# A change to a kernel

A Trainium2 kernel in raw Bass for eight cores. Each change is traced through the code before it is run; then its result is given, and at the end why.

## The inputs

From the reference program:

~~~python
D_MODEL = 1024
BATCH = 4
SEQ = 4096
DEPTH = 1
N_META = 16
CONV_WIDTH = D_MODEL
CONV_KERNEL = 31
POOL_WIDTH = D_MODEL
POOL_WINDOWS = (2, 4, 8, 16)
N_POOL_GROUPS = len(POOL_WINDOWS)
POOL_GROUP_DIM = POOL_WIDTH // N_POOL_GROUPS
N_BRANCHES = 2
D_FF = int(math.ceil(8 * D_MODEL / 3 / 256) * 256)
D_IN = 2 * CONV_WIDTH + POOL_WIDTH + N_BRANCHES * D_MODEL
RMS_EPS = 1e-6
LN_EPS = 1e-5
kernel_name = "hybrid_conv_pool_gated_encoder_block"
def setup_inputs(seed: int = 0) -> dict:
    key = jax.random.key(seed)
    ks = jax.random.split(key, 24)
    f32 = jnp.float32
    L, D = DEPTH, D_MODEL
    def nrm(k, shape, fan_in):
        return jax.random.normal(k, shape, f32) * (fan_in ** -0.5)
    def gain(k, shape):
        return 1.0 + 0.05 * jax.random.normal(k, shape, f32)
    return {
        "x": jax.random.normal(ks[0], (BATCH, SEQ, D), f32),
        "meta_tokens": jax.random.normal(ks[1], (N_META, D), f32),
        "g_mix": gain(ks[2], (L, D)),
        "w_in": nrm(ks[3], (L, D, D_IN), D),
        "b_gate": 0.02 * jax.random.normal(ks[4], (L, N_BRANCHES * D), f32),
        "w_dw": nrm(ks[5], (L, CONV_KERNEL, CONV_WIDTH), CONV_KERNEL),
        "b_dw": 0.02 * jax.random.normal(ks[6], (L, CONV_WIDTH), f32),
        "ln_g": gain(ks[7], (L, CONV_WIDTH)),
        "ln_b": 0.02 * jax.random.normal(ks[8], (L, CONV_WIDTH), f32),
        "w_conv_out": nrm(ks[9], (L, CONV_WIDTH, D), CONV_WIDTH),
        "w_pool": nrm(ks[10], (L, N_POOL_GROUPS, POOL_GROUP_DIM, POOL_GROUP_DIM), POOL_GROUP_DIM),
        "pool_scale": gain(ks[11], (L, POOL_WIDTH)),
        "w_pool_out": nrm(ks[12], (L, POOL_WIDTH, D), POOL_WIDTH),
        "w_o": nrm(ks[13], (L, D, D), D),
        "g_ffn": gain(ks[14], (L, D)),
        "w_ffn_gate": nrm(ks[15], (L, D, D_FF), D),
        "w_ffn_up": nrm(ks[16], (L, D, D_FF), D),
        "w_ffn_down": nrm(ks[17], (L, D_FF, D), D_FF),
        "g_final": gain(ks[18], (D,)),
    }
~~~

## The kernel

This version passes the check below.

~~~python
import collections
import numpy as np
import concourse.bass as bass
import concourse.mybir as mybir
from concourse.bass_utils import run_bass_kernel_spmd
F32 = mybir.dt.float32
BF16 = mybir.dt.bfloat16
ALU = mybir.AluOpType
AF = mybir.ActivationFunctionType
D = 1024
KC = 8
SEQ = 4096
BATCH = 4
NMETA = 16
DFF = 2816
NFC = DFF // 128
NCORES = 8
TOK = 2048
TT = 512
NB = TOK // TT
HALO = 16
PH = 4
NPC = 5
PW = 416
EXT = NPC * PW
HE = EXT // PH
HP = PW // PH
NG = 16
KW = 31
WINS = (2, 4, 8, 16)
RMS_EPS = 1e-6
LN_EPS = 1e-5
NSLOT = 9
PIECES = ((0, 256), (256, 256), (512, 256), (768, 416), (1184, 448), (1632, 448))
START = """q00 q01 q03 q02 a00 a01 a02 a03 S0 q11 n00 q10 n01 a10 q12 q13 a11 a12 t00 a13 t02 S1 t01 q23 n10 t03
q21 q22 n11 t04 q20 t12 a21 a20 t15 t05 a22 a23 t10 S2 q33 q30 q31 t11 q32 n20 t13 n21 a30 t14 t16 t06 t21 t22 t23
t26 a31 a32 t07 a33 S3 q43 t24 q42 q40 n30 n31 q41 a40 a41 q53 t25 q51 t17 t27 t20 t30 a42 t31 t32 a43 q52 t33 S4
a51 q50 n40 n41 a50 t34 t35 t36 t37 a52 a53 t40 t41 t42 S5 t43 t44 n51 n50 w0 t45 t46 t47 t50 t51 t52 t53 t54 t55
t56 t57"""
NX = len(PIECES)
RW = TT + 5
HALVES = ((0, 1024), (1024, 1024))
S_W = 1040
GRAN = 32
QSTRIDE = 1 << 22
PSUM_BASE = 1 << 21
(PC_BGA, PC_BGB, PC_PSC, PC_GMIX, PC_GFFN, PC_GFIN) = range(0, 48, 8)
PC_BDW, PC_LNG, PC_LNB = 48, 80, 112
PC_COLS = 144
class Prod:
    def __init__(self, sem):
        self.sem = sem
        self.count = 0
class Rec(Prod):
    def __init__(self, name, sem, is_pe=False):
        super().__init__(sem)
        self.name = name
        self.is_pe = is_pe
        self.ops = []
        self.waited = {}
class Sched:
    def __init__(self):
        self.bases = {}
        self.lw = {}
        self.rd = {}
        self.gcache = {}
    def gran(self, ap):
        name = ap.tensor.name
        if name not in self.bases:
            return ()
        key = (name, ap.offset, tuple(ap.ap), str(ap.dtype))
        g = self.gcache.get(key)
        if g is not None:
            return g
        base, row = self.bases[name]
        esz = mybir.dt.size(ap.dtype)
        prow, pcnt = [int(v) for v in list(ap.ap)[0]]
        p0 = (int(ap.offset) * esz) // row
        off = (int(ap.offset) * esz) % row
        pstep = max(1, prow * esz // row)
        quads = range(p0 // 32, (p0 + (pcnt - 1) * pstep) // 32 + 1)
        dims = [(int(s), int(c)) for (s, c) in list(ap.ap)[1:]] or [(1, 1)]
        ls, lc = dims[-1]
        span = ((lc - 1) * abs(ls) + 1) * esz
        offs = [off]
        for (s, c) in dims[:-1]:
            if s == 0 or c == 1:
                continue
            offs = [o + i * s * esz for o in offs for i in range(c)]
        gs = set()
        for o in offs:
            lo = (base + o) // GRAN
            hi = (base + o + span - 1) // GRAN + 1
            for q in quads:
                gs.update(range(lo + q * QSTRIDE, hi + q * QSTRIDE))
        g = frozenset(gs)
        self.gcache[key] = g
        return g
    def _deps(self, rg, wg, prod, val):
        deps = {}
        def upd(p, v):
            if deps.get(p, 0) < v:
                deps[p] = v
        lw, rd = self.lw, self.rd
        for g in rg:
            w = lw.get(g)
            if w is not None:
                upd(*w)
        for g in wg:
            w = lw.get(g)
            if w is not None:
                upd(*w)
            r = rd.get(g)
            if r:
                for p, v in r.items():
                    upd(p, v)
        for g in rg:
            r = rd.get(g)
            if r is None:
                rd[g] = {prod: val}
            else:
                r[prod] = val
        for g in wg:
            lw[g] = (prod, val)
            rd[g] = None
        return deps
    def _waits(self, rec, deps):
        for p, v in deps.items():
            if p is rec:
                if rec.is_pe:
                    continue
                assert v <= rec.count, "self-dependency on unsignaled op"
            if rec.waited.get(p, 0) >= v:
                continue
            rec.waited[p] = v
            rec.ops.append(("wait", p.sem, v))
    def _sets(self, reads, writes, xr, xw):
        rg = set(xr)
        for a in reads:
            rg.update(self.gran(a))
        wg = set(xw)
        for a in writes:
            wg.update(self.gran(a))
        return rg, wg
    def op(self, rec, fn, reads, writes, signal=True):
        rg, wg = self._sets(reads, writes, (), ())
        deps = self._deps(rg, wg, rec, rec.count + 1)
        self._waits(rec, deps)
        rec.ops.append(("ins", fn, signal))
        if signal:
            rec.count += 1
    def dma(self, rec, dsem, out_ap, in_ap, xr=(), xw=(), val=None):
        rg, wg = self._sets([in_ap], [out_ap], xr, xw)
        if val is None:
            val = dsem.count + 16
        deps = self._deps(rg, wg, dsem, val)
        if deps.get(dsem) == val:
            del deps[dsem]
        self._waits(rec, deps)
        rec.ops.append(("dma", out_ap, in_ap, dsem.sem))
        dsem.count += 16
    def wait_prod(self, rec, prod, val=None):
        val = prod.count if val is None else val
        if val > 0 and rec.waited.get(prod, 0) < val:
            rec.waited[prod] = val
            rec.ops.append(("wait", prod.sem, val))
def replay(e, rec):
    for o in rec.ops:
        if o[0] == "wait":
            e.wait_ge(o[1], o[2])
        elif o[0] == "ins":
            r = o[1](e)
            if o[2]:
                r.then_inc(rec.sem, 1)
        else:
            e.dma_start(out=o[1], in_=o[2]).then_inc(o[3], 16)
def build_nc():
    nc = bass.Bass("TRN2", target_bir_lowering=False)
    S = Sched()
    def din(name, shape, dt=F32):
        return nc.dram_tensor(name, list(shape), dt, kind="ExternalInput")
    xp_d = din("xp", [128, KC * EXT])
    xr_d = din("xr", [NB, 128, KC * TT])
    w_in = din("w_in", [40, 128, 1024])
    w_co = din("w_conv_out", [8, 128, 1024])
    w_pl = din("w_pool", [4, 128, 512])
    w_po = din("w_pool_out", [8, 128, 1024])
    w_o = din("w_o", [8, 128, 1024])
    w_fg = din("w_ffn_gate", [NFC, 128, 1024])
    w_fu = din("w_ffn_up", [NFC, 128, 1024])
    w_fd = din("w_ffn_down", [8, 128, NFC * 128])
    pc_d = din("pc", [128, PC_COLS])
    ic_d = din("invc", [128, 32])
    cw_d = din("cw", [NG, 128, 768])
    pm_d = din("pmask", [128, 128])
    out_d = nc.dram_tensor("out", [NB, 128, KC * TT], F32, kind="ExternalOutput")
    h1_d = nc.dram_tensor("h1d", [NB, 128, KC * TT], F32, kind="Internal")
    a_d = nc.dram_tensor("ad", [KC, 128, PH, HE], BF16, kind="Internal")
    base0 = (nc.sbuf_base + 63) // 64 * 64
    top = nc.sbuf_top
    cur = [base0]
    uid = [0]
    def at(name, shape, dt, off):
        uid[0] += 1
        t = nc.alloc_sbuf_tensor_at(f"{name}", list(shape), dt, offset=off)
        row = int(np.prod(shape[1:])) * mybir.dt.size(dt)
        assert off + row <= top, (name, off + row, top)
        S.bases[t.name] = (off, row)
        return t
    def reserve(nbytes):
        off = cur[0]
        cur[0] += (nbytes + 63) // 64 * 64
        assert cur[0] <= top, (cur[0], top)
        return off
    def alloc(name, shape, dt):
        return at(name, shape, dt, reserve(int(np.prod(shape[1:])) * mybir.dt.size(dt)))
    pc = alloc("pc_s", [128, PC_COLS], F32)
    ones = alloc("ones_s", [128, 128], F32)
    invc = alloc("invc_s", [128, 32], F32)
    eps = alloc("eps_s", [128, 2], F32)
    tmp8 = alloc("tmp8", [128, 8], F32)
    hb = alloc("hb", [128, 16], F32)
    oA = reserve(KC * EXT * 2)
    oB = reserve(KC * EXT * 4)
    oM = reserve(KC * TOK * 2)
    oW = reserve(16896)
    oS = reserve(NSLOT * 2048)
    NZT = 21
    oZ = reserve(NZT * 2048)
    uT = at("uT", [128, KC, PH, HE], BF16, oA)
    psb = [at(f"psb{c}", [128, EXT], F32, oB + c * EXT * 4) for c in range(KC)]
    sqx = at("sqx", [128, KC, EXT], F32, oB)
    mT = at("mT", [128, KC, PH, TT], BF16, oM)
    slot = [at(f"wslot{i}", [128, 1024], BF16, oS + i * 2048) for i in range(NSLOT)]
    slotf = [at(f"wslotf{i}", [128, 512], F32, oS + i * 2048) for i in range(NSLOT)]
    dcell = [at(f"d{c}", [128, 2, 4, 256], F32, oB + c * EXT * 4) for c in range(KC)]
    cell = [at(f"cell{c}", [128, 2, 4, 2, 256], BF16, oB + c * EXT * 4) for c in range(KC)]
    actT = [[cell[c][:, b // 2, 2 * (b % 2):2 * (b % 2) + 2, 1, :] for b in range(NB)] for c in range(KC)]
    mrg = [[cell[c][:, b // 2, 2 * (b % 2):2 * (b % 2) + 2, 0, :] for b in range(NB)] for c in range(KC)]
    def dpair(g):
        return dcell[g // 2][:, :, 2 * (g % 2):2 * (g % 2) + 2, :].rearrange("p h g x -> p h (g x)")
    def dpart(g, h):
        return dcell[g // 2][:, h, 2 * (g % 2):2 * (g % 2) + 2, :]
    acc_s = at("acc_s", [128, 2, 2, 256], F32, oW)
    acc_q = at("acc_q", [128, 2, 2, 256], F32, oW + 4096)
    cw = [at(f"cw{i}", [128, 2, 3, 4, 32], BF16, oW + 12288 + i * 1536) for i in range(3)]
    weff = at("weff", [128, KC, 1024], BF16, oW)
    xoffs = [oM, oM + 256 * 32, oM + 512 * 32, oZ, oZ + 416 * 32, oW]
    xb = [at(f"xb{i}", [128, KC, n], F32, o) for i, ((_, n), o) in enumerate(zip(PIECES, xoffs))]
    z = oZ
    RB = 16 * HE
    rep = [at(f"rep{i}", [128, 8, HE], BF16, o) for i, o in
           enumerate((z, z + RB, oB + 6 * EXT * 4, oB + 7 * EXT * 4, z + 24064, z + 32384))]
    z += 2 * RB
    dsq = [at("dsq0", [128, 2, 2, 256], F32, z), at("dsq1", [128, 2, 2, 256], F32, oW + 8192)]
    z += 4096
    sg = [at(f"sg{i}", [128, PW], F32, z + i * PW * 4) for i in range(2)]
    z += 2 * PW * 4
    aT = [at(f"aT{i}", [128, PH, HE], BF16, z + i * EXT * 2) for i in range(2)]
    z += 2 * EXT * 2
    s1 = at("s1", [128, S_W], F32, z)
    s2 = at("s2", [128, S_W], F32, z + S_W * 4)
    z += 2 * S_W * 4
    cw.append(at("cw3", [128, 2, 3, 4, 32], BF16, z))
    z += 1536
    pmask = at("pmask_s", [128, 128], F32, z)
    z += 512
    assert z <= oZ + NZT * 2048, (z - oZ, NZT * 2048)
    zt = [at(f"zt{i}", [128, TT], F32, oZ + i * 2048) for i in range(NZT)]
    h1b = [at("h1b0", [128, KC, TT], F32, oM), at("h1b1", [128, KC, TT], F32, oM + 16384),
           at("h1b2", [128, KC, TT], F32, oZ + 16384), at("h1b3", [128, KC, TT], F32, oW)]
    sq1 = [at(f"sq1_{i}", [128, TT], F32, oZ + i * 2048) for i in range(3)]
    ac1 = [at(f"ac1_{i}", [128, TT], F32, oZ + 6144 + i * 2048) for i in range(2)]
    sgf = [at(f"sgf{i}", [128, TT], F32, oZ + 10240 + i * 2048) for i in range(3)]
    vT = at("vT", [128, KC, TOK], BF16, oA)
    foff = [oM + i * 4096 for i in range(8)] + [oW + i * 4096 for i in range(4)] + \
           [oB + i * 4096 for i in range(10)]
    fT = [at(f"fT{j}", [128, TOK], BF16, foff[j]) for j in range(NFC)]
    FDB = NFC * 128 * 2
    fdoff = [oB + 40960 + i * FDB for i in range(4)] + [oZ + 16384 + i * FDB for i in range(4)]
    assert fdoff[3] + FDB <= oM and fdoff[7] + FDB <= oZ + NZT * 2048 + 2048
    wfd = [at(f"wfd{c}", [128, NFC, 128], BF16, fdoff[c]) for c in range(KC)]
    h2b = [at("h2b0", [128, KC, TT], F32, oA), at("h2b1", [128, KC, TT], F32, oA + 16384),
           at("h2b2", [128, KC, TT], F32, oS)]
    psum = []
    for i in range(8):
        t = nc.alloc_psum_tensor(f"ps{i}", [128, 512], F32)
        S.bases[t.name] = (PSUM_BASE * GRAN + i * 2048, 2048)
        psum.append(t)
    ring = [0]
    def nb():
        b = ring[0]
        ring[0] = (b + 1) % 6
        return psum[b]
    def sem(name):
        return nc.alloc_semaphore(name)
    PE = Rec("pe", sem("s_pe"), is_pe=True)
    ACT = Rec("act", sem("s_act"))
    DVE = Rec("dve", sem("s_dve"))
    POOL = Rec("pool", sem("s_pool"))
    SP = Rec("sp", sem("s_sp"))
    def dsem(name):
        return Prod(sem(name))
    cst = dsem("d_const")
    pcs = dsem("d_pc")
    cw_sem = [dsem(f"d_cw{i}") for i in range(4)]
    pms = dsem("d_pmask")
    slot_sem = [dsem(f"d_slot{i}") for i in range(NSLOT)]
    x_sem = [dsem(f"d_x{i}") for i in range(NX)]
    rep_sem = [dsem(f"d_rep{i}") for i in range(6)]
    ad_sem = [dsem(f"d_ad{i}") for i in range(4)]
    rg_sem = [dsem(f"d_rg{i}") for i in range(2 * KC)]
    h1_sem = [dsem(f"d_h1{i}") for i in range(NB)]
    sp_sem = [dsem(f"d_sp{i}") for i in range(NB)]
    fd_sem = [dsem(f"d_fd{i}") for i in range(KC)]
    h2_sem = [dsem(f"d_h2{i}") for i in range(3)]
    out_sem = dsem("d_out")
    def mm(out, lhsT, rhs, start, stop, signal=None):
        S.op(PE, lambda e: e.matmul(out, lhsT=lhsT, rhs=rhs, start=start, stop=stop),
             [lhsT, rhs], [out], signal=stop if signal is None else signal)
    def act(out, in_, func, bias=None, scale=1.0):
        kw = {}
        reads = [in_]
        if bias is not None:
            kw["bias"] = bias
            reads.append(bias)
        if not isinstance(scale, float):
            reads.append(scale)
        S.op(ACT, lambda e: e.activation(out=out, in_=in_, func=func, scale=scale, **kw), reads, [out])
    def tt(eng, out, a, b, op):
        S.op(eng, lambda e: e.tensor_tensor(out=out, in0=a, in1=b, op=op), [a, b], [out])
    def ts(eng, out, a, s, op):
        S.op(eng, lambda e: e.tensor_scalar(out=out, in0=a, scalar1=s, scalar2=None, op0=op),
             [a] + ([] if isinstance(s, float) else [s]), [out])
    def cp(eng, out, a):
        S.op(eng, lambda e: e.tensor_copy(out=out, in_=a), [a], [out])
    def ts2(eng, out, a, s, s2_, op0, op1):
        S.op(eng, lambda e: e.tensor_scalar(out=out, in0=a, scalar1=s, scalar2=s2_, op0=op0, op1=op1), [a, s], [out])
    def stt(eng, out, a, s, b, op0, op1):
        S.op(eng, lambda e: e.scalar_tensor_tensor(out=out, in0=a, scalar=s, in1=b, op0=op0, op1=op1),
             [a, b] + ([] if isinstance(s, float) else [s]), [out])
    def pcc(col, c):
        return pc[:, col + c:col + c + 1]
    wl = []
    for c in range(KC):
        wl.append((f"pool{c}", w_in.ap()[16 + c], False))
    for c in range(KC):
        wl.append((f"val{c}", w_in.ap()[c], False))
        wl.append((f"gate{c}", w_in.ap()[8 + c], False))
    def wl_gate(n, c):
        wl.append((f"g{n}{c}", w_in.ap()[(24 if n == "A" else 32) + c], False))
    def wl_po(n):
        wl.append((f"po{n}", w_po.ap()[n], False))
    wl_gate("A", 0)
    wl_gate("A", 1)
    wl_gate("B", 0)
    for g in range(4):
        wl.append((f"wpl{g}", w_pl.ap()[g], True))
    wl_po(0)
    wl_po(1)
    wl_gate("B", 1)
    for n in range(2, KC):
        wl_po(n)
    def wl_co(c):
        wl.append((f"co{c}", w_co.ap()[c], False))
    wl_gate("A", 2)
    wl_co(0)
    wl_gate("B", 2)
    wl_co(1)
    for c in range(3, KC):
        wl_gate("A", c)
        wl_gate("B", c)
        wl_co(c - 1)
    wl_co(7)
    for c in range(KC):
        wl.append((f"wo{c}", w_o.ap()[c], False))
    for j in range(NFC):
        wl.append((f"fg{j}", w_fg.ap()[j], False))
        wl.append((f"fu{j}", w_fu.ap()[j], False))
    free = collections.deque(range(NSLOT))
    wnext = [0]
    whome = {}
    def load_one():
        name, src, raw = wl[wnext[0]]
        wnext[0] += 1
        s = free.popleft()
        whome[name] = s
        dst = slotf[s][:] if raw else slot[s][:]
        S.dma(POOL, slot_sem[s], dst, src)
    def prefetch():
        while free and wnext[0] < len(wl):
            load_one()
    def w(name, k=None, n0=None, n1=None):
        s = whome[name]
        if k is None:
            return slot[s][:, n0:n1]
        return slot[s][:, k * 128:(k + 1) * 128]
    def release(*names):
        for n in names:
            free.append(whome.pop(n))
        prefetch()
    bg = collections.deque()
    def pump(n):
        for _ in range(n):
            if bg:
                bg.popleft()()
    def pump_until(done, key):
        while key not in done:
            bg.popleft()()
    def x_load(p):
        o, n = PIECES[p]
        S.dma(SP if p == 0 else POOL, x_sem[p], xb[p][:].rearrange("p k t -> p (k t)"), xp_d.ap()[:, KC * o:KC * (o + n)])
    x_load(0)
    S.dma(SP, pcs, pc[:], pc_d.ap())
    S.dma(SP, cst, invc[:], ic_d.ap())
    for p in range(NX):
        if p:
            x_load(p)
        if p < 4:
            load_one()
            load_one()
    prefetch()
    S.op(DVE, lambda e: e.memset(ones[:], 1.0 / D), [], [ones[:]])
    S.op(DVE, lambda e: e.memset(eps[:, 0:1], RMS_EPS), [], [eps[:, 0:1]])
    S.op(DVE, lambda e: e.memset(eps[:, 1:2], LN_EPS), [], [eps[:, 1:2]])
    e_rms, e_ln = eps[:, 0:1], eps[:, 1:2]
    act(tmp8[:, 0:1], e_rms, AF.Ln, bias=e_rms)
    def par(ap):
        return ap.rearrange("p (e x) -> p e x", e=PH)
    def alt(ap):
        return ap.rearrange("p (x e) -> p e x", e=PH)
    def two(ap):
        return ap.rearrange("p (f x) -> p f x", f=2)
    def square(p, h):
        o, n = PIECES[p]
        dst, x = sqx[:, 2 * h:2 * h + 2, o:o + n], xb[p][:, 2 * h:2 * h + 2, :]
        if p == 0 and h >= 2:
            tt(DVE, dst, x, x, ALU.mult)
        else:
            act(dst, x, AF.Square)
    def add_squares(p, i):
        o, n = PIECES[p]
        a_, b_, w_ = ((0, 2, 2), (4, 6, 2), (0, 4, 2), (0, 1, 1))[i]
        dst = sqx[:, a_:a_ + w_, o:o + n]
        tt(DVE, dst, dst, sqx[:, b_:b_ + w_, o:o + n], ALU.add)
    def s1_stat(p):
        o, n = PIECES[p]
        st = psum[6][:, 0:n]
        mm(st, ones[:], sqx[:, 0, o:o + n], True, True)
        act(st, st, AF.Ln, bias=e_rms)
        act(psum[7][:, 0:n], st, AF.Exp, scale=-0.5)
    def s1_norm(p, h):
        o, n = PIECES[p]
        for k in range(4 * h, 4 * h + 4):
            stt(DVE, uT[:, k, :, o // PH:(o + n) // PH], par(xb[p][:, k, :]), pcc(PC_GMIX, k), par(psum[7][:, 0:n]),
                ALU.mult, ALU.mult)
    def pool_tile(p, c):
        o, n = PIECES[p]
        b = nb()
        for k in range(KC):
            mm(par(b[:, 0:n]), w(f"pool{c}", k), uT[:, k, :, o // PH:(o + n) // PH], k == 0, k == KC - 1)
        act(alt(psb[c][:, o:o + n]), par(b[:, 0:n]), AF.Copy)
        if p == NX - 1:
            release(f"pool{c}")
    win_done = set()
    def windows(c, ti):
        g = c // 2
        wd = WINS[g]
        out = []
        t0, n = HALVES[ti]
        lo = t0 + HALO - wd // 2
        width = n + wd - 1
        step, tgl = 1, 0
        src = psb[c][:, lo:lo + width]
        m = mT[:, c, :, t0 // PH:(t0 + n) // PH]
        own = alt(psb[c][:, HALO + t0:HALO + t0 + n])
        if wd == 2:
            out.append(lambda: (tt(DVE, m, alt(src[:, 0:n]), own, ALU.subtract),
                                win_done.add(c) if ti else None))
            return out
        while step < wd:
            nw = width - step
            dst = (s1, s2)[tgl][:, 0:nw]
            out.append(lambda dst=dst, a=src[:, 0:nw], b=src[:, step:step + nw]:
                       tt(DVE, dst, a, b, ALU.add))
            src, width = dst, nw
            step *= 2
            tgl ^= 1
        assert width == n
        def fin(src=src):
            stt(DVE, m, alt(src), 1.0 / wd, own, ALU.mult, ALU.subtract)
            if ti:
                tt(DVE, tmp8[:], src[:, n - 8:n], invc[:, g * 8:(g + 1) * 8], ALU.mult)
                tt(DVE, mT[:, c, :, TOK // PH - 8 // PH:TOK // PH], alt(tmp8[:]),
                   alt(psb[c][:, HALO + TOK - 8:HALO + TOK]), ALU.subtract)
                win_done.add(c)
        out.append(fin)
        return out
    for t in START.split():
        k, p, i = t[0], int(t[1]), int(t[2:] or 0)
        if k == "q":
            square(p, i)
        elif k == "a":
            add_squares(p, i)
        elif k == "S":
            s1_stat(p)
        elif k == "n":
            s1_norm(p, i)
        elif k == "t":
            pool_tile(p, i)
            pump(1)
        else:
            for c in (6, 7):
                bg.extend(windows(c, 0))
    S.dma(SP, pms, pmask[:], pm_d.ap())
    ts(DVE, hb[:], pc[:, PC_BGA:PC_BGA + 16], 0.5, ALU.mult)
    for c in (6, 7):
        bg.extend(windows(c, 1))
    for c in range(6):
        for h in range(2):
            bg.extend(windows(c, h))
    def load_cw(g):
        S.dma(POOL, cw_sem[g % 4], cw[g % 4][:].rearrange("p i q j m -> p (i q j m)"), cw_d.ap()[g])
    def vg(c):
        for p in range(NPC):
            sl = slice(p * HP, (p + 1) * HP)
            bv, bg_ = nb(), nb()
            for k in range(KC):
                mm(par(bg_[:, 0:PW]), w(f"gate{c}", k), uT[:, k, :, sl], k == 0, k == KC - 1)
            for k in range(KC):
                mm(par(bv[:, 0:PW]), w(f"val{c}", k), uT[:, k, :, sl], k == 0, k == KC - 1)
            s_ = sg[p % 2][:]
            act(s_, bg_[:, 0:PW], AF.Sigmoid)
            tt(DVE, aT[c % 2][:, :, sl], par(bv[:, 0:PW]), par(s_), ALU.mult)
            if p == 2:
                a_out(c, 0, 3 * HP)
            pump(1)
        a_out(c, 3 * HP, HE)
        release(f"gate{c}", f"val{c}")
    def a_out(c, lo, hi):
        h = 0 if lo == 0 else 1
        S.dma(POOL, ad_sem[2 * (c % 2) + h], a_d.ap()[c][:, :, lo:hi], aT[c % 2][:, :, lo:hi], xw=[("ad", c, h)])
    def rix(g):
        return g % 2 + (4 if g // 2 == KC - 1 else 2 * (g // 2 % 2))
    def im2col(c):
        if c == 1:
            pump_until(win_done, 6)
            pump_until(win_done, 7)
        for h in range(2):
            S.wait_prod(SP, ad_sem[2 * (c % 2) + h], 16 * (c // 2 + 1))
        for i in range(2):
            r_i = rix(2 * c + i)
            tot = rep_sem[r_i].count + 16 * 8
            for j in range(8):
                src = bass.AP(a_d, (128 * c + 64 * i + 8 * j) * EXT, [[1, 4], [HE, 32], [1, RW]])
                S.dma(SP, rep_sem[r_i], rep[r_i][:, j, 0:RW], src, val=tot)
    def hgx(t):
        return t[:].rearrange("p h g x -> p h (g x)")
    def flat(t):
        return t[:].rearrange("p h g x -> p (h g x)")
    def conv(c):
        pump_until(win_done, c)
        for g in (2 * c, 2 * c + 1):
            for i in range(2):
                ps = nb()
                for q, x0 in enumerate((0, 4, 5)):
                    for j in range(4):
                        o = ps[32 * j:32 * j + 32, :]
                        lt = cw[g % 4][:, i, q, j, :]
                        r_ = rep[rix(g)][:, 4 * i + j, x0:x0 + TT]
                        S.op(PE, lambda e, o=o, lt=lt, r_=r_, q=q, j=j: e.matmul(
                            o, lhsT=lt, rhs=r_, start=(q == 0), stop=(q == 2), tile_position=(0, 32 * j)),
                            [lt, r_], [o], signal=(q == 2 and j == 3))
                bd = pcc(PC_BDW, 2 * g + i)
                act(dcell[g // 2][:, :, 2 * (g % 2) + i, :], two(ps[:]), AF.Identity, bias=bd)
                act((acc_q if g == 0 else dsq[g % 2])[:, :, i, :], two(ps[:]), AF.Square, bias=bd)
            if g == 1:
                tt(DVE, hgx(acc_s), dpair(0), dpair(1), ALU.add)
            elif g > 1:
                tt(DVE, hgx(acc_s), hgx(acc_s), dpair(g), ALU.add)
            if g > 0:
                tt(DVE, flat(acc_q), flat(acc_q), flat(dsq[g % 2]), ALU.add)
            pump(2)
            if g + 4 < NG:
                load_cw(g + 4)
    vg(0)
    im2col(0)
    for g in range(4):
        load_cw(g)
    vg(1)
    im2col(1)
    for c in range(2, KC):
        vg(c)
        conv(c - 2)
        if c == KC - 1:
            pump(len(bg))
        im2col(c)
    zfree = collections.deque(range(NZT))
    def ztile():
        return zfree.popleft()
    def tile_mm(wname, rhs, weff_c=None):
        b = nb()
        for k in range(KC):
            lhsT = w(wname, k) if weff_c is None else weff[:, k, weff_c * 128:(weff_c + 1) * 128]
            mm(two(b[:]), lhsT, rhs(k), k == 0, k == KC - 1)
        return b
    def u_rhs(b):
        x0 = HALO // PH + 256 * (b // 2)
        return lambda k: uT[:, k, 2 * (b % 2):2 * (b % 2) + 2, x0:x0 + 256]
    sA = {}
    t2 = {}
    def A(c, b):
        ps = tile_mm(f"gA{c}", u_rhs(b))
        i = sA[c, b] = ztile()
        act(zt[i][:], ps[:], AF.Tanh, bias=hb[:, c:c + 1], scale=0.5)
    def Bm(c, b):
        ps = tile_mm(f"gB{c}", u_rhs(b))
        i = t2[c, b] = ztile()
        act(zt[i][:], ps[:], AF.Tanh, bias=hb[:, KC + c:KC + c + 1], scale=0.5)
    def P(c, b):
        ps = tile_mm(None, lambda k: mT[:, k, 2 * (b % 2):2 * (b % 2) + 2, 256 * (b // 2):256 * (b // 2) + 256],
                     weff_c=c)
        i = t2[c, b]
        stt(DVE, zt[i][:], zt[i][:], 1.0, ps[:], ALU.add, ALU.mult)
    def C(c, b):
        ps = tile_mm(f"co{c}", lambda k: actT[k][b])
        i, j = sA.pop((c, b)), t2.pop((c, b))
        stt(DVE, zt[i][:], zt[i][:], 1.0, ps[:], ALU.add, ALU.mult)
        tt(DVE, mrg[c][b], two(zt[i][:]), two(zt[j][:]), ALU.add)
        zfree.append(i)
        zfree.append(j)
    zfree = collections.deque(range(NZT))
    conv(6)
    for c in range(2):
        for b in range(NB):
            A(c, b)
            pump(2)
        release(f"gA{c}")
    conv(7)
    pump(len(bg))
    ln_ids = []
    def ln_stat():
        pm, pq = psum[6], psum[7]
        for acc, ps in ((acc_s, pm), (acc_q, pq)):
            tt(DVE, acc[:, :, 0, :], acc[:, :, 0, :], acc[:, :, 1, :], ALU.add)
            mm(two(ps[:]), pmask[:], acc[:, :, 0, :], True, True)
        ln_ids.append(ztile())
        ln_ids.append(ztile())
        var, mean = zt[ln_ids[0]][:], zt[ln_ids[1]][:]
        act(mean, pm[:], AF.Copy)
        act(var, pm[:], AF.Square)
        tt(DVE, var, pq[:], var, ALU.subtract)
    def ln_rstd():
        var = zt[ln_ids[0]][:]
        act(var, var, AF.Ln, bias=e_ln)
        act(psum[7][:], var, AF.Exp, scale=-0.5)
        zfree.append(ln_ids[0])
    def half2(t, h):
        ap = t[:, 256 * h:256 * h + 256]
        return bass.AP(ap.tensor, ap.offset, [list(ap.ap)[0], [0, 2], [1, 256]])
    def silu(h, c):
        for q in range(4):
            G = 4 * c + q
            act(cell[c][:, h, q, 0, :], dcell[c][:, h, q, :], AF.Silu, bias=pcc(PC_LNB, G), scale=pcc(PC_LNG, G))
        for q in range(4):
            S.dma(SP, rg_sem[h * KC + c], cell[c][32 * q:32 * q + 32, h, :, 1, :], cell[c][:, h, q, 0, :], val=64)
    def ln_steps(h):
        far = [g for g in range(NG) if (g % 3 if h else g % 2)]
        sent = [0]
        def send(n):
            mean = half2(zt[ln_ids[1]], h)
            while sent[0] < min(n, len(far)):
                d = dpart(far[sent[0]], h)
                tt(POOL, d, d, mean, ALU.subtract)
                sent[0] += 1
        def step(g):
            send(sum(f <= g + 4 for f in far))
            d = dpart(g, h)
            if g not in far:
                tt(DVE, d, d, half2(psum[6], h), ALU.subtract)
            tt(DVE, d, d, half2(psum[7], h), ALU.mult)
            if h and g == NG - 1:
                zfree.append(ln_ids[1])
            if g >= 4 and g % 2 == 0:
                silu(h, g // 2 - 2)
        return [lambda g=g: step(g) for g in range(NG)] + [lambda: silu(h, KC - 2), lambda: silu(h, KC - 1)]
    def wps(g, km):
        return slot[whome[f"wpl{g}"]][:, km * 512:km * 512 + 256]
    def wps_scale(g):
        for km in range(2):
            src = slotf[whome[f"wpl{g}"]][:, km * 256:(km + 1) * 256]
            if WINS[g] == 2:
                ts2(POOL, wps(g, km), src, pcc(PC_PSC, 2 * g + km), 0.5, ALU.mult, ALU.mult)
            else:
                ts(POOL, wps(g, km), src, pcc(PC_PSC, 2 * g + km), ALU.mult)
    def fold(g):
        for ki in range(2):
            for h in range(2):
                ps = nb()
                for km in range(2):
                    mm(ps[:], wps(g, km)[:, ki * 128:(ki + 1) * 128],
                       w(f"po{2 * g + km}", None, h * 512, (h + 1) * 512), km == 0, km == 1)
                dst = weff[:, 2 * g + ki, h * 512:(h + 1) * 512]
                if h:
                    cp(DVE, dst, ps[:])
                else:
                    act(dst, ps[:], AF.Copy)
        release(f"wpl{g}", f"po{2 * g}", f"po{2 * g + 1}")
    for g in range(4):
        wps_scale(g)
    Bm(0, 0)
    Bm(0, 1)
    Bm(0, 2)
    ln_stat()
    Bm(0, 3)
    release("gB0")
    ln_rstd()
    bg.extend(ln_steps(0))
    bg.extend(ln_steps(1))
    def B1(b):
        Bm(1, b)
        pump(2)
    fold(0)
    pump(2)
    B1(0)
    B1(1)
    fold(1)
    pump(2)
    B1(2)
    fold(2)
    pump(2)
    B1(3)
    release("gB1")
    fold(3)
    pump(2)
    for c in range(2):
        for b in range(NB):
            P(c, b)
            pump(1)
    for b in range(NB):
        A(2, b)
        pump(2)
    def BP(c, b):
        while not zfree:
            pump(1)
        Bm(c, b)
        P(c, b)
        pump(1)
    C(0, 0)
    BP(2, 0)
    C(0, 1)
    BP(2, 1)
    C(1, 0)
    pump(2)
    C(1, 1)
    BP(2, 2)
    BP(2, 3)
    release("gA2", "gB2")
    pump(len(bg))
    C(0, 2)
    C(0, 3)
    release("co0")
    C(1, 2)
    C(1, 3)
    release("co1")
    for c in range(3, KC):
        for b in range(NB):
            A(c, b)
            Bm(c, b)
            P(c, b)
            C(c - 1, b)
        release(f"gA{c}", f"gB{c}", f"co{c - 1}")
    def x_res(eng, b):
        S.dma(eng, h1_sem[b], h1b[b][:].rearrange("p k t -> p (k t)"), xr_d.ap()[b])
    x_res(POOL, 0)
    for b in range(NB):
        C(7, b)
    release("co7")
    S.wait_prod(SP, slot_sem[whome["wo7"]])
    for b in (1, 2, 3):
        x_res(SP, b)
    def sumsq(src, n, c, eng, w_=TT):
        a = ac1[n % 2][:, 0:w_]
        if c == 0:
            act(a, src, AF.Square)
        else:
            q = sq1[c % 3][:, 0:w_]
            act(q, src, AF.Square)
            tt(eng, a, a, q, ALU.add)
    def rms_stat(n, w_=TT, last=None):
        mm(psum[6][:, 0:w_], ones[:], ac1[n % 2][:, 0:w_], True, last is None)
        if last is not None:
            mm(psum[6][:, 0:w_], ones[:], last, False, True)
        t = sq1[0][:, 0:w_]
        act(t, psum[6][:, 0:w_], AF.Ln, bias=e_rms)
        act(psum[7][:, 0:w_], t, AF.Exp, scale=-0.5)
    def v_norm(b, c):
        h = h1b[b]
        stt(DVE, vT[:, c, b * TT:(b + 1) * TT], h[:, c, :], pcc(PC_GFFN, c), psum[7][:], ALU.mult, ALU.mult)
        if c < KC - 1:
            return
        S.dma(SP, sp_sem[b], h1_d.ap()[b], h[:].rearrange("p k t -> p (k t)"))
    for b in range(NB):
        for c in range(KC):
            ps = nb()
            for k in range(KC):
                mm(two(ps[:]), w(f"wo{c}", k), mrg[k][b], k == 0, k == KC - 1)
            h = h1b[b][:, c, :]
            stt(DVE, h, ps[:], 0.5, h, ALU.mult, ALU.add)
            sumsq(h, b, c, POOL)
            if b == NB - 1:
                release(f"wo{c}")
            if b > 1:
                v_norm(b - 2, c)
            if c == KC - 1 and b > 0:
                rms_stat(b - 1)
    def gu(j, b):
        tok = slice(b * TT, (b + 1) * TT)
        pg, pu = nb(), nb()
        for k in range(KC):
            mm(pg[:], w(f"fg{j}", k), vT[:, k, tok], k == 0, k == KC - 1)
        for k in range(KC):
            mm(pu[:], w(f"fu{j}", k), vT[:, k, tok], k == 0, k == KC - 1)
        s_ = sgf[(j * NB + b) % 3][:]
        act(s_, pg[:], AF.Silu)
        tt(DVE, fT[j][:, tok], pu[:], s_, ALU.mult)
    for c in range(KC):
        v_norm(2, c)
    for j in range(2):
        for b in range(2):
            gu(j, b)
    rms_stat(3)
    for c in range(KC):
        v_norm(3, c)
    gu(0, 2)
    gu(1, 2)
    gu(0, 3)
    release("fg0", "fu0")
    gu(1, 3)
    release("fg1", "fu1")
    for j in range(2, NFC):
        for b in range(NB):
            gu(j, b)
        release(f"fg{j}", f"fu{j}")
        if j < 2 + KC:
            c = j - 2
            S.dma(POOL, fd_sem[c], wfd[c][:].rearrange("p j m -> p (j m)"), w_fd.ap()[c])
    def h2_load(b):
        q = b % 3
        S.wait_prod(SP, sp_sem[b])
        S.dma(SP, h2_sem[q], h2b[q][:].rearrange("p k t -> p (k t)"), h1_d.ap()[b])
    for b in range(3):
        h2_load(b)
    def out_norm(b, o, w_):
        h = h2b[b % 3]
        for c in range(KC):
            x = h[:, c, o:o + w_]
            stt(DVE, x, x, pcc(PC_GFIN, c), psum[7][:, 0:w_], ALU.mult, ALU.mult)
            if w_ < TT and c % 2:
                S.dma(SP, out_sem, out_d.ap()[b].rearrange("p (k t) -> p k t", k=KC)[:, c - 1:c + 1, o:o + w_],
                      h[:, c - 1:c + 1, o:o + w_])
        if w_ == TT:
            S.dma(SP, out_sem, out_d.ap()[b], h[:].rearrange("p k t -> p (k t)"))
    parts = [(0, 0, TT), (1, 0, TT), (2, 0, TT), (3, 0, 256), (3, 256, 256)]
    for n, (b, o, w_) in enumerate(parts):
        for c in range(KC):
            ps = nb()
            for j in range(NFC):
                mm(ps[:, 0:w_], wfd[c][:, j, :], fT[j][:, b * TT + o:b * TT + o + w_], j == 0, j == NFC - 1)
            x = h2b[b % 3][:, c, o:o + w_]
            tt(DVE, x, ps[:, 0:w_], x, ALU.add)
            if n == 4 and c == KC - 1:
                act(sq1[c % 3][:, 0:w_], x, AF.Square)
            else:
                sumsq(x, n, c, DVE, w_)
            if c == 1 and n > 0:
                pb, po, pw_ = parts[n - 1]
                rms_stat(n - 1, pw_)
                out_norm(pb, po, pw_)
                if n == 1:
                    h2_load(3)
    rms_stat(4, 256, sq1[(KC - 1) % 3][:, 0:256])
    out_norm(3, 256, 256)
    S.wait_prod(SP, out_sem)
    assert wnext[0] == len(wl) and not bg
    with nc.Block() as block:
        @block.tensor
        def _(e):
            replay(e, PE)
        @block.scalar
        def _(e):
            replay(e, ACT)
        @block.vector
        def _(e):
            replay(e, DVE)
        @block.gpsimd
        def _(e):
            replay(e, POOL)
        @block.sync
        def _(e):
            replay(e, SP)
    return nc
def _cols(wm, n):
    k = wm.shape[0] // 128
    return np.ascontiguousarray(wm.reshape(k, 128, n, 128).transpose(2, 1, 0, 3)).reshape(n, 128, k * 128)
def _host_inputs(inputs):
    f32 = np.float32
    x = np.asarray(inputs["x"], f32)
    meta = np.asarray(inputs["meta_tokens"], f32)
    def arr(name):
        return np.asarray(inputs[name], f32)[0]
    def fm(v):
        return np.asarray(v, f32).reshape(KC, 128).T
    pc = np.zeros((128, PC_COLS), f32)
    bg = arr("b_gate")
    for col, v in ((PC_BGA, bg[:D]), (PC_BGB, bg[D:]), (PC_PSC, arr("pool_scale")), (PC_GMIX, arr("g_mix")),
                   (PC_GFFN, arr("g_ffn")), (PC_GFIN, np.asarray(inputs["g_final"], f32))):
        pc[:, col:col + 8] = fm(v)
    for col, v in ((PC_BDW, arr("b_dw")), (PC_LNG, arr("ln_g")), (PC_LNB, arr("ln_b"))):
        pc[:, col:col + 2 * NG] = np.repeat(v.reshape(2 * NG, 32), PH, 1).T
    wdw = arr("w_dw").reshape(KW, NG, 2, 4, 8)
    cw = np.zeros((NG, 4, 8, PH, 2, 3, 4, 8, PH), f32)
    for q in range(3):
        for a in range(4):
            if q == 2 and a < 3:
                continue
            for pi in range(PH):
                for po in range(PH):
                    tap = PH * (4 * q + a if q < 2 else 8) + pi - 1 - po
                    if 0 <= tap < KW:
                        for ch in range(8):
                            cw[:, a, ch, pi, :, q, :, ch, po] = wdw[tap, :, :, :, ch]
    pmask = np.zeros((128, 128), f32)
    for e in range(PH):
        pmask[e::PH, e::PH] = 1.0 / D
    T = SEQ + NMETA
    w_pool = arr("w_pool")
    shared = {
        "w_in": _cols(arr("w_in"), 40),
        "w_conv_out": _cols(arr("w_conv_out"), 8),
        "w_pool": np.ascontiguousarray(
            w_pool.transpose(0, 2, 1).reshape(4, 2, 128, 256).transpose(0, 2, 1, 3)).reshape(4, 128, 512),
        "w_pool_out": np.ascontiguousarray(arr("w_pool_out")).reshape(8, 128, 1024),
        "w_o": _cols(arr("w_o"), 8),
        "w_ffn_gate": _cols(arr("w_ffn_gate"), NFC),
        "w_ffn_up": _cols(arr("w_ffn_up"), NFC),
        "w_ffn_down": _cols(arr("w_ffn_down"), 8),
        "pc": pc, "pmask": pmask, "cw": cw.reshape(NG, 128, 768),
    }
    maps = []
    for core in range(NCORES):
        b, half = core // 2, core % 2
        xe = np.zeros((EXT, D), f32)
        if half == 0:
            xe[0:HALO] = meta[NMETA - HALO:NMETA]
            xe[HALO:] = x[b, 0:EXT - HALO]
        else:
            xe[0:HALO + TOK] = x[b, TOK - HALO:SEQ]
        invc = np.zeros((128, 32), f32)
        for g, w in enumerate(WINS):
            left = w // 2
            right = w - 1 - left
            for jj in range(8):
                if half == 0:
                    cnt = w
                else:
                    t = T - 8 + jj
                    cnt = min(t + right + 1, T) - max(t - left, 0)
                invc[:, g * 8 + jj] = 1.0 / cnt
        m = dict(shared)
        m["xp"] = np.concatenate(
            [xe[o:o + n].reshape(n // PH, PH, KC, 128).transpose(3, 2, 1, 0).reshape(128, KC * n) for o, n in PIECES], 1)
        m["xr"] = np.ascontiguousarray(
            xe[HALO:HALO + TOK].reshape(2, 256, 2, 2, KC, 128).transpose(0, 2, 5, 4, 3, 1)).reshape(NB, 128, KC * TT)
        m["invc"] = invc
        maps.append(m)
    return maps
def _gather(results, core):
    o = np.asarray(results[core]["out"]).reshape(2, 2, 128, KC, 2, 256)
    return o.transpose(0, 5, 1, 4, 3, 2).reshape(TOK, D)
_NC_CACHE = {}
def kernel(**inputs):
    maps = _host_inputs(inputs)
    if "nc" not in _NC_CACHE:
        _NC_CACHE["nc"] = build_nc()
    nc = _NC_CACHE["nc"]
    res = run_bass_kernel_spmd(nc, maps, core_ids=list(range(NCORES)))
    out = np.empty((BATCH, SEQ, D), np.float32)
    for core in range(NCORES):
        b, half = core // 2, core % 2
        out[b, half * TOK:(half + 1) * TOK] = _gather(res.results, core)
    return out
~~~

## The check

Each version is built for the chip and then run in the instruction-level simulator with its race detector on. The run must end, and the outputs must be finite and agree with the reference within bounds. A version can fail by a data race, a semaphore race, a deadlock, NaN or inf, wrong values, a read of memory that it has not written, or a refusal by the build. The simulator fills memory that was never written with NaN and refuses most reads of bytes that still belong to an earlier tile.

## Change 1, to the kernel above

~~~diff
--- before.py
+++ after.py
@@ -228,7 +228,7 @@
     NZT = 21
     oZ = reserve(NZT * 2048)
     uT = at("uT", [128, KC, PH, HE], BF16, oA)
-    psb = [at(f"psb{c}", [128, EXT], F32, oB + c * EXT * 4) for c in range(KC)]
+    psb = [at(f"psb{c}", [128, PH, HE], F32, oB + c * EXT * 4) for c in range(KC)]
     sqx = at("sqx", [128, KC, EXT], F32, oB)
     mT = at("mT", [128, KC, PH, TT], BF16, oM)
     slot = [at(f"wslot{i}", [128, 1024], BF16, oS + i * 2048) for i in range(NSLOT)]
@@ -258,8 +258,8 @@
     z += 2 * PW * 4
     aT = [at(f"aT{i}", [128, PH, HE], BF16, z + i * EXT * 2) for i in range(2)]
     z += 2 * EXT * 2
-    s1 = at("s1", [128, S_W], F32, z)
-    s2 = at("s2", [128, S_W], F32, z + S_W * 4)
+    s1 = at("s1", [128, PH, S_W // PH], F32, z)
+    s2 = at("s2", [128, PH, S_W // PH], F32, z + S_W * 4)
     z += 2 * S_W * 4
     cw.append(at("cw3", [128, 2, 3, 4, 32], BF16, z))
     z += 1536
@@ -459,7 +459,7 @@
         b = nb()
         for k in range(KC):
             mm(par(b[:, 0:n]), w(f"pool{c}", k), uT[:, k, :, o // PH:(o + n) // PH], k == 0, k == KC - 1)
-        act(alt(psb[c][:, o:o + n]), par(b[:, 0:n]), AF.Copy)
+        act(psb[c][:, :, o // PH:(o + n) // PH], par(b[:, 0:n]), AF.Copy)
         if p == NX - 1:
             release(f"pool{c}")
     win_done = set()
@@ -467,32 +467,42 @@
         g = c // 2
         wd = WINS[g]
         out = []
-        t0, n = HALVES[ti]
-        lo = t0 + HALO - wd // 2
-        width = n + wd - 1
-        step, tgl = 1, 0
-        src = psb[c][:, lo:lo + width]
-        m = mT[:, c, :, t0 // PH:(t0 + n) // PH]
-        own = alt(psb[c][:, HALO + t0:HALO + t0 + n])
+        n = 256
+        x0 = HALO // PH + n * ti
+        p = psb[c]
+        m = mT[:, c, :, n * ti:n * ti + n]
+        own = p[:, :, x0:x0 + n]
+        def add(o, a, b_, op=ALU.add):
+            return lambda: tt(DVE, o, a, b_, op)
         if wd == 2:
-            out.append(lambda: (tt(DVE, m, alt(src[:, 0:n]), own, ALU.subtract),
+            out.append(add(m[:, 1:4, :], p[:, 0:3, x0:x0 + n], own[:, 1:4, :], ALU.subtract))
+            out.append(lambda: (tt(DVE, m[:, 0, :], p[:, 3, x0 - 1:x0 - 1 + n], own[:, 0, :], ALU.subtract),
                                 win_done.add(c) if ti else None))
             return out
-        while step < wd:
-            nw = width - step
-            dst = (s1, s2)[tgl][:, 0:nw]
-            out.append(lambda dst=dst, a=src[:, 0:nw], b=src[:, step:step + nw]:
-                       tt(DVE, dst, a, b, ALU.add))
-            src, width = dst, nw
-            step *= 2
-            tgl ^= 1
-        assert width == n
+        lo = {4: 1, 8: 1, 16: 2}[wd]
+        wa = n + {4: 1, 8: 2, 16: 4}[wd]
+        b0 = x0 - lo
+        out.append(add(s1[:, 0:3, 0:wa], p[:, 0:3, b0:b0 + wa], p[:, 1:4, b0:b0 + wa]))
+        out.append(add(s1[:, 3, 0:wa], p[:, 3, b0:b0 + wa], p[:, 0, b0 + 1:b0 + 1 + wa]))
+        if wd == 4:
+            out.append(add(s2[:, 2:4, 0:n], s1[:, 0:2, 1:1 + n], s1[:, 2:4, 1:1 + n]))
+            out.append(add(s2[:, 0:2, 0:n], s1[:, 2:4, 0:n], s1[:, 0:2, 1:1 + n]))
+            src = s2[:, :, 0:n]
+        else:
+            wc = wa - 1
+            out.append(add(s2[:, 0:2, 0:wc], s1[:, 0:2, 0:wc], s1[:, 2:4, 0:wc]))
+            out.append(add(s2[:, 2:4, 0:wc], s1[:, 2:4, 0:wc], s1[:, 0:2, 1:1 + wc]))
+            out.append(add(s1[:, :, 0:wc - 1], s2[:, :, 0:wc - 1], s2[:, :, 1:wc]))
+            src = s1[:, :, 0:n]
+            if wd == 16:
+                out.append(add(s2[:, :, 0:n], s1[:, :, 0:n], s1[:, :, 2:2 + n]))
+                src = s2[:, :, 0:n]
         def fin(src=src):
-            stt(DVE, m, alt(src), 1.0 / wd, own, ALU.mult, ALU.subtract)
+            stt(DVE, m, src, 1.0 / wd, own, ALU.mult, ALU.subtract)
             if ti:
-                tt(DVE, tmp8[:], src[:, n - 8:n], invc[:, g * 8:(g + 1) * 8], ALU.mult)
-                tt(DVE, mT[:, c, :, TOK // PH - 8 // PH:TOK // PH], alt(tmp8[:]),
-                   alt(psb[c][:, HALO + TOK - 8:HALO + TOK]), ALU.subtract)
+                t8 = par(tmp8[:])
+                tt(DVE, t8, src[:, :, n - 2:n], par(invc[:, g * 8:(g + 1) * 8]), ALU.mult)
+                tt(DVE, mT[:, c, :, TT - 2:TT], t8, own[:, :, n - 2:n], ALU.subtract)
                 win_done.add(c)
         out.append(fin)
         return out
@@ -552,7 +562,7 @@
             r_i = rix(2 * c + i)
             tot = rep_sem[r_i].count + 16 * 8
             for j in range(8):
-                src = bass.AP(a_d, (128 * c + 64 * i + 8 * j) * EXT, [[1, 4], [HE, 32], [1, RW]])
+                src = bass.AP(a_d, (128 * c + 64 * i + 8 * j) * EXT, [[HE, 32], [1, 4], [1, RW]])
                 S.dma(SP, rep_sem[r_i], rep[r_i][:, j, 0:RW], src, val=tot)
     def hgx(t):
         return t[:].rearrange("p h g x -> p h (g x)")
@@ -919,7 +929,7 @@
     for col, v in ((PC_BDW, arr("b_dw")), (PC_LNG, arr("ln_g")), (PC_LNB, arr("ln_b"))):
         pc[:, col:col + 2 * NG] = np.repeat(v.reshape(2 * NG, 32), PH, 1).T
     wdw = arr("w_dw").reshape(KW, NG, 2, 4, 8)
-    cw = np.zeros((NG, 4, 8, PH, 2, 3, 4, 8, PH), f32)
+    cw = np.zeros((NG, 8, PH, 4, 2, 3, 4, 8, PH), f32)
     for q in range(3):
         for a in range(4):
             if q == 2 and a < 3:
@@ -929,7 +939,7 @@
                     tap = PH * (4 * q + a if q < 2 else 8) + pi - 1 - po
                     if 0 <= tap < KW:
                         for ch in range(8):
-                            cw[:, a, ch, pi, :, q, :, ch, po] = wdw[tap, :, :, :, ch]
+                            cw[:, ch, pi, a, :, q, :, ch, po] = wdw[tap, :, :, :, ch]
     pmask = np.zeros((128, 128), f32)
     for e in range(PH):
         pmask[e::PH, e::PH] = 1.0 / D
@@ -966,7 +976,7 @@
                 else:
                     t = T - 8 + jj
                     cnt = min(t + right + 1, T) - max(t - left, 0)
-                invc[:, g * 8 + jj] = 1.0 / cnt
+                invc[:, g * 8 + 2 * (jj % PH) + jj // PH] = 1.0 / cnt
         m = dict(shared)
         m["xp"] = np.concatenate(
             [xe[o:o + n].reshape(n // PH, PH, KC, 128).transpose(3, 2, 1, 0).reshape(128, KC * n) for o, n in PIECES], 1)
~~~

### Trace

1. The diff, in order.
 - `psb[c]` becomes `[128, PH, HE]`, same offset `oB + c*EXT*4`, same 8320 bytes per partition.
 - `s1`, `s2` become `[128, 4, 260]`, same bytes.
 - `pool_tile` writes `psb[c][:, :, o//4:(o+n)//4]` instead of `alt(psb[c][:, o:o+n])`.
 - `windows` is rewritten by phase.
 - `im2col` source AP becomes `[[HE,32],[1,4],[1,RW]]`.
 - host `cw` axes become (group, channel, phase, a, ...).
 - host `invc` columns become `2*(jj%4)+jj//4`.
 No semaphore, bank or tag changes.

2. im2col and `cw`. `a_d` is `[KC,128,PH,HE]`, so a channel steps 4*520 = 2080 and a phase 520. Thirty-two steps of HE cover 8 channels times 4 phases, channel-major; then a = 0..3. The partition is (ch*4+pi)*4+a. The host array `(NG, 8, PH, 4, ...)`, filled as `cw[:, ch, pi, a, ...]`, flattens to the same 128 rows. The last read of a row is 3+516 = 519, inside 520. Destination and source hold 128*517 elements each. This hunk is consistent.

3. Window arithmetic. Token 4x+e sits at `psb[c][:, e, x]`, and x0 is 4 or 260.
 - wd 16: b0 = x0-2, wa = 260, exactly the width of `s1`. The furthest read is `p[:, 0, b0+1:b0+1+wa]`, ending at 260-2+1+260 = 519, within 520. Pair, four, eight (`s2[x]+s2[x+1]`), sixteen (`s1[x]+s1[x+2]`) give tokens t-8..t+7, as before.
 - wd 8: b0 = x0-1, four-sums of width 257, eight-sums of width 256, start t-4. Correct.
 - wd 4: phase 0 gives `s1[2,0]+s1[0,1]`, start t-2; phases 2 and 3 give `s1[0:2,1:]+s1[2:4,1:]`, also start t-2. Correct.
 - wd 2: phase e takes e-1, and phase 0 takes phase 3 at x-1. Correct.
 Every read of `s1` and `s2` lies inside the width just written, and all producers are DVE ops whose self-waits `_waits` emits.

4. Edge fix. `par(tmp8[:])` is 4 by 2, matched with `src[:, :, n-2:n]` and `par(invc[...])`. Host column 2e+x holds jj = 4x+e, which is the same token. This matches. All operands are SBUF F32 or BF16 on VectorE; shapes agree.

5. The pool write over shared memory. `sqx = at("sqx", [128, KC, EXT], F32, oB)` covers the same bytes: `sqx[:, k, col]` is byte `oB + k*8320 + col*4`, that is, the flat column `col` of `psb[k]`. In the old layout, piece p wrote columns o..o+n, exactly the columns whose squares had been consumed by S of that piece. In the new layout, piece p writes columns e*520 + o/4 for e = 0..3.
 - Piece 0: 0–63, 520–583, 1040–1103, 1560–1623.
 - Piece 1: 64–127, 584–647, 1104–1167, 1624–1687.
 Squares of piece 2 live in columns 512–767, of piece 3 in 768–1183, of piece 4 in 1184–1631, of piece 5 in 1632–2079. Does a pool write meet squares not yet consumed, or do later squares hit pool results?

6. Order from `START`, first trips: `... S0 ... t00 a13 t02 S1 t01 q23 n10 t03 q21 q22 n11 t04 q20 ...`.
 - t00 writes `psb[0]` columns 520–583 (phase 1). Afterwards `q20` runs `square(2, 0)`: `dst = sqx[:, 0:2, 512:768]`. That overwrites the phase-1 results of t00 and t01 with squares of x. The window code later reads those columns. Wrong pool values follow already from this.
 - S0 and S1 read columns 0–255 and 256–511 of `sqx[:, 0]`. Before S1 the pool tiles run are t00 and t02; t00 touches 0–63 and columns from 520 up, neither inside 256–511. S0 and S1 are intact.

7. Piece 2 statistics. `... t11`-free prefix: `q20 t12 a21 a20 t15 t05 a22 a23 t10 S2`.
 - t12 writes `psb[2]` column 584–647, then a20 adds `sqx[:, 2:4, 512:768]` into heads 0 and 1: some squares are replaced by pool values. That alone shifts the sum by about an eighth and keeps it positive.
 - a22 and a23 leave the full sum of squares in `sqx[:, 0, 512:768]`.
 - t10 is next: c = 0, o = 256, n = 256, so x = 64..127. Its phase-1 part lands on flat columns 520+64 = 584 to 647 of `psb[0]`, inside 512–767. The full sum is replaced by signed projection outputs.
 - S2 then runs `mm(st, ones[:], sqx[:, 0, 512:768], True, True)` and `act(st, st, AF.Ln, bias=e_rms)`.

8. Is this an unordered overlap instead? `gran` computes granules from `bases` of both tensors with the same physical base. For the t10 output, offsets over e give phase 1 at 520*4 + 256 bytes, which meets the granules of `sqx`. The ACT write waits for the DVE write of a23, and the S2 matmul waits for the ACT write. The clobber is fully ordered, so no race; it happens on every schedule.

9. Values at S2. Sixty-four columns (72..135 of st) hold the sum over 128 partitions of pool projections divided by 1024. Normalised inputs with `w_in` scaled by fan_in^-0.5 give entries of order 1 with either sign; the sum divided by 1024 is about ±0.011, far larger than 1e-6. About half of 64 tokens give a negative argument to `Ln`. The Trainium skill says an activation handles special inputs by per-function constants, but does not state the result of Ln below zero; mathematically it is undefined, and a simulator's logarithm gives NaN. `Exp` with scale -0.5 carries NaN to `psum[7]`, and `s1_norm(2, h)` multiplies it into `uT`, which feeds every pool, gate and value matmul of those tokens.

10. Remaining places. `rep[2]` and `rep[3]` lie over `psb[6]`, `psb[7]`; `pump_until(win_done, 6)` and 7 still precede them in im2col(1), and `fin` still adds c when ti is 1. `dcell[c]` writes follow `pump_until(win_done, c)`. Nothing new. Later pieces repeat the fault: t00's phase 2 and 3 columns also lie under pieces 3 and 4.

11. Weighing. The layout change breaks the column match between `psb` and `sqx`. Two certain consequences: pool results overwritten by later squares (finite but wrong), and the sum of squares replaced by signed data just before S2. The second is met first as a visible failure, since the logarithm of negative numbers should give NaN on the way to the output. Wrong values are the fallback if the simulator's Ln stays finite there. The forecast is NaN.

Verdict before the run: it produces NaN or inf (chance of passing: 2 in 100).

### Result

The version read memory that it had not written, or went out of bounds.

~~~text
RuntimeError: Attempt to read data for sbuf tensor sqx_58 (id: 21) accessed memory that's potentially conflicting with
  - psb4_54 (line 205, 
~~~

## Trying a fix

Steps 5 to 7 already found this fault. The message shows it first at another tile: `a21` reads `sqx` (sqx_58) head 4 at columns 512–767 after `t04` wrote columns 520–583 of `psb4` (psb4_54). The message is cut after line 205. The repair gives `sqx` the same phase layout as `psb`.

~~~diff
--- before.py
+++ after.py
@@ -230,5 +230,5 @@
     uT = at("uT", [128, KC, PH, HE], BF16, oA)
     psb = [at(f"psb{c}", [128, PH, HE], F32, oB + c * EXT * 4) for c in range(KC)]
-    sqx = at("sqx", [128, KC, EXT], F32, oB)
+    sqx = at("sqx", [128, KC * PH, HE], F32, oB)
     mT = at("mT", [128, KC, PH, TT], BF16, oM)
     slot = [at(f"wslot{i}", [128, 1024], BF16, oS + i * 2048) for i in range(NSLOT)]
@@ -434,5 +434,6 @@
     def square(p, h):
         o, n = PIECES[p]
-        dst, x = sqx[:, 2 * h:2 * h + 2, o:o + n], xb[p][:, 2 * h:2 * h + 2, :]
+        dst = sqx[:, 2 * h * PH:(2 * h + 2) * PH, o // PH:(o + n) // PH]
+        x = xb[p][:, 2 * h:2 * h + 2, :].rearrange("p k t -> p (k t)").rearrange("p (e x) -> p e x", e=2 * PH)
         if p == 0 and h >= 2:
             tt(DVE, dst, x, x, ALU.mult)
@@ -442,10 +443,11 @@
         o, n = PIECES[p]
         a_, b_, w_ = ((0, 2, 2), (4, 6, 2), (0, 4, 2), (0, 1, 1))[i]
-        dst = sqx[:, a_:a_ + w_, o:o + n]
-        tt(DVE, dst, dst, sqx[:, b_:b_ + w_, o:o + n], ALU.add)
+        xs = slice(o // PH, (o + n) // PH)
+        dst = sqx[:, a_ * PH:(a_ + w_) * PH, xs]
+        tt(DVE, dst, dst, sqx[:, b_ * PH:(b_ + w_) * PH, xs], ALU.add)
     def s1_stat(p):
         o, n = PIECES[p]
         st = psum[6][:, 0:n]
-        mm(st, ones[:], sqx[:, 0, o:o + n], True, True)
+        mm(par(st), ones[:], sqx[:, 0:PH, o // PH:(o + n) // PH], True, True)
         act(st, st, AF.Ln, bias=e_rms)
         act(psum[7][:, 0:n], st, AF.Exp, scale=-0.5)
~~~

Squares and pool results of a piece now share exactly the same bytes per head, and different pieces are disjoint, so each pool write again follows the statistic that consumed its squares. Host `xp` is phase-major within a piece, so token order in `psum[7]` is kept. The `sqx` size stays 66560 bytes per partition. Every access has two free dimensions. Remaining risks are the chained rearrange and an error in the rewritten windows that this fault hid; both look small. Chance of passing: 91 in 100.

The patched version passed the check.

The run confirms that matching the layouts of `sqx` and `psb` clears the refusal and that the outputs agree; no hunk was tested alone, and the patched version was not run on a chip. It is a cure: each piece again owns its columns, with no wait added by hand. It gives up no part of the change, and the printed code shows no other place to mend.

## Why change 1 failed

The deciding rule is the check's own: it refuses most reads of bytes that still belong to an earlier tile, and the read by `a21` is one of them. Before the change, `pool_tile` wrote only columns o to o+n, whose squares that piece's statistic had already consumed. A chip would be harmed: `_deps` orders the accesses, so squares are replaced by pool outputs on every schedule (not run).

The trace in hindsight. The forecast of NaN was not what came; the run stopped earlier, though the column mismatch was found. Step 5 gave the columns that decide it, but step 7 begins after `t04`.

Step 11, "The second is met first as a visible failure": false. `a21` reads what `t04` wrote, before `t10` and `S2`.

Step 7, "shifts the sum by about an eighth": true of `t12` alone, but the step passes over `t04`, `t15` and `t05`. In columns 584–647, `t12` removes head 2 and `t15`, after `a21`, removes heads 5 and 7, three eighths in all.

Step 7, "leave the full sum of squares": false for the same reason. Columns 520–583 also lose three eighths: head 4 to `t04`, and heads 5 and 7 to `t05` after `a21`.

Step 9's NaN rests on a guess about Ln of a negative number. The results do not settle it.

The overwrite of pool results in step 6 is also gone in the patched version. That version keeps the im2col, window and edge code cleared in steps 2 to 4, and it passed.

To carry over. When one of two tensors aliased at the same offset changes layout, recompute which bytes each piece touches in both, and walk the issue order for the first read of one name after a write under the other.
